# A change to a kernel

A Trainium2 kernel in raw Bass. Each change is traced through the code before it is run; then its result is given, and at the end why.

## The inputs

From the reference program:

~~~python
D_MODEL = 1024
BATCH = 1
SEQ = 256
DEPTH = 2
MIX_WIDTH = D_MODEL
MLA_HEADS = 8
MLA_V = (MIX_WIDTH // 2) // MLA_HEADS
MLA_NOPE = 64
MLA_ROPE = 32
MLA_Q_LORA = D_MODEL // 4
MLA_KV_LORA = D_MODEL // 8
FOX_HEADS = 8
FOX_HEAD_DIM = (MIX_WIDTH // 2) // FOX_HEADS
FOX_W = FOX_HEADS * FOX_HEAD_DIM
IN_SPLITS = (MLA_Q_LORA, MLA_KV_LORA, MLA_ROPE, FOX_W, FOX_W, FOX_W, FOX_HEADS)
IN_COLS = sum(IN_SPLITS)
Q_BLOCK = 128
ROPE_THETA = 10000.0
D_FF = D_MODEL * 7 // 2
N_EXPERTS = 8
TOP_K = 2
EPS = 1e-6
DEPTH_2 = 1
HEAD_DIM = 64
RWKV_HEADS = 8
RWKV_DIM = RWKV_HEADS * HEAD_DIM
LORA_W = 64
LORA_A = 64
LORA_G = 128
RWKV_COLS = 3 * RWKV_DIM + LORA_W + LORA_A + LORA_G
ATTN_PATTERNS = ((128, 1), (512, 4), (2048, 16))
ATTN_HEADS_PER_GROUP = 4
ATTN_HEADS = ATTN_HEADS_PER_GROUP * len(ATTN_PATTERNS)
ATTN_DIM = ATTN_HEADS * HEAD_DIM
ATTN_COLS = 3 * ATTN_DIM
ATTN_OUT_DIM = ATTN_HEADS_PER_GROUP * HEAD_DIM
ROT_DIM = HEAD_DIM // 4
ROPE_THETA_2 = 500000.0
def setup_inputs(seed=0):
    out = dict(first_inputs(seed))
    for name, value in second_inputs(seed + 1).items():
        if name != "x":
            out[name + "_2"] = value
    return out
def setup_inputs(seed=0):
    import zlib
    import numpy as np
    out = dict(_drawn_inputs(seed))
    spreads = {}
    factors = {'q_norm_g': 3.171,
     'norm1_g_2': 2.999,
     'a_gate0_2': 2.722,
     'gn_w_2': 25.458,
     'gn_b_2': 22.396,
     'q_norm_g_2': 6.99,
     'k_norm_g_2': 8.0,
     'b_merge_2': 6.474,
     'b_router_group_2': 33.715,
     'b_router_expert_2': 38.968,
     'norm2_g_2': 7.449}
    for name, (base, spread) in spreads.items():
        noise = np.random.default_rng([zlib.crc32(name.encode()), seed]).standard_normal(out[name].shape)
        drawn = base * np.exp(spread * noise) if base else spread * noise
        out[name] = jnp.asarray(drawn.astype(out[name].dtype))
    for name, factor in factors.items():
        out[name] = (out[name] * factor).astype(out[name].dtype)
    return out
~~~

## The kernel

This version passes the check below. Parts that the changes do not touch are left out, as marked.

~~~python
import itertools
from contextlib import ExitStack, nullcontext
import numpy as np
import concourse.bass as bass
from concourse import mybir
ALU = mybir.AluOpType
ACT = mybir.ActivationFunctionType
F32 = mybir.dt.float32
I32 = mybir.dt.int32
AX = mybir.AxisListType.X
P = 128
D = 1024
# ... lines 13 to 155 left out
class Core:
# ... lines 157 to 171 left out
        self.bank = [ctx.enter_context(nc.psum_tensor(f"bank{i}", [P, 512], F32)) for i in range(8)]
# ... lines 173 to 191 left out
    def close(self):
        for s in self.counters.values():
# ... lines 194 to 210 left out
def keep_warm(k, bank, n):
    ident = k.t("ident")
    for _ in range(n):
        k.nc.tensor.matmul(bank[:, 0:P], ident, ident, start=True, stop=True)
# ... lines 215 to 234 left out
def stage_setup(k, loads, nxt, side):
# ... lines 236 to 241 left out
    with nc.Block() as block:
# ... lines 243 to 266 left out
        def _(pe):
# ... lines 268 to 270 left out
            keep_warm(k, k.bank[7], 32)
# ... lines 272 to 282 left out
    def __init__(self, k, square, groups, bank, lead="ones", count=None):
        self.k, self.square, self.groups, self.bank = k, square, groups, bank
# ... lines 285 to 315 left out
        self.k, self.bank = k, bank
# ... lines 317 to 364 left out
def stage_mixer(k, l, loads, nxt, norm, nxt_norm, side=None):
# ... lines 366 to 369 left out
    with ExitStack() as ctx:
# ... lines 371 to 398 left out
        with nc.Block() as block:
# ... lines 400 to 428 left out
            def _(pe):
# ... lines 430 to 472 left out
                keep_warm(k, k.bank[7], 10 if l else 5)
# ... lines 474 to 597 left out
        with nc.Block() as block:
# ... lines 599 to 602 left out
            def _(pe):
# ... lines 604 to 617 left out
                keep_warm(k, k.bank[6], 6)
                nxt_norm.pe_sum_last(pe)
                keep_warm(k, k.bank[6], 4)
# ... lines 621 to 632 left out
                link(v.tensor_scalar(inverse, group_sums, 1.0 / 512, EPS, ALU.mult, ALU.add))
                v.reciprocal(inverse, inverse).then_inc(*S("var_ready").up())
                dve.wait_ge(*S("lat_root").at(1))
                for n in range(DT):
                    dve.wait_ge(*(S("tile_done").at(n // 2 + 1) if n % 2 == 0 else loads.done(10 + n // 2)))
                    part, share = parts[n % 2], k.mod[:, l, 16 + n:17 + n]
                    v.tensor_tensor(part, out_banks[n % 4], inverse, ALU.mult).then_inc(*S("tile_out").up())
                    dve.wait_ge(*S("tile_out").last())
                    link(v.scalar_tensor_tensor(k.xT[:, n, :], part[:, 0, :], share, k.xT[:, n, :], ALU.mult, ALU.add))
                    v.scalar_tensor_tensor(k.xT[:, n, :], part[:, 1, :], share, k.xT[:, n, :], ALU.mult, ALU.add)\
                        .then_inc(*S("x_out").up())
                    if 1 <= n < DT - 1:
                        nxt_norm.dve_add(dve, n)
        k.close()
def dve_angles(k, link, cos, sin, a, r, freq):
    v = k.nc.vector
    link(v.tensor_copy(a, k.posi[:, :]))
    link(v.tensor_scalar(a, a, freq, None, ALU.mult))
    link(v.tensor_scalar(r, a, float(1 / (2 * np.pi)), 12582912.0, ALU.mult, ALU.add))
    link(v.tensor_scalar(r, r, -12582912.0, None, ALU.add))
    parts = (6.28125, 0.0019350051879882812, 2 * np.pi - 6.28125 - 0.0019350051879882812)
    for part in parts:
        link(v.scalar_tensor_tensor(a, r, -float(part), a, ALU.mult, ALU.add))
    link(v.tensor_scalar(sin[:, :], a, 3.1415925, -3.1415925, ALU.min, ALU.max))
    link(v.tensor_scalar(r, sin[:, :], -1.0, None, ALU.mult))
    link(v.tensor_tensor(r, r, sin[:, :], ALU.max))
    link(v.tensor_scalar(cos[:, :], r, -1.0, float(np.pi / 2), ALU.mult, ALU.add))
def causal_attention(k, kinds, prob, pT, sums, gains, sq, oT):
    nc = k.nc
    S = k.counter
    units = [(kind, qb, h0) for qb in reversed(range(TT)) for kind in range(2) for h0 in (0, 4)]
    N = len(units)
    scores_done, max_ready, exp_done = S("tile_done"), S("max_ready"), S("exp_done")
    prob_ready, turn_done, turn_out = S("prob_ready"), S("turn_done"), S("turn_out")
    o_done, o_out, o_squared = S("o_done"), S("o_out"), S("o_squared")
    probs = [prob[:, i * 1024:(i + 1) * 1024].rearrange("p (h n) -> p h n", h=4) for i in range(2)]
    pairs = [[k.bank[2 * i + b][:, :].rearrange("p (h n) -> p h n", h=2) for b in range(2)] for i in range(2)]
    turned = [pT[:, i, :, :].rearrange("p (b h) n -> p b h n", b=2) for i in range(2)]
    def heads_max(u, b):
        return sums[:, u % 2, 2 * b:2 * b + 2]
    with nc.Block() as block:
        @block.tensor
        def _(pe):
            def scores(u):
                kind, qb, h0 = units[u]
                q, kk, _, rows = kinds[kind]
                nk = P * (qb + 1)
                if u >= 2:
                    pe.wait_ge(*exp_done.at(u - 1))
                for i in range(4):
                    mm = nc.tensor.matmul(pairs[u % 2][i // 2][:, i % 2, 0:nk],
                                          q[0:rows, h0 + i, qb * P:(qb + 1) * P], kk[0:rows, h0 + i, 0:nk],
                                          start=True, stop=True)
                    if i % 2:
                        mm.then_inc(*scores_done.up())
            def turn(u):
                _, qb, _ = units[u]
                pe.wait_ge(*prob_ready.at(u + 1))
                if u >= 1:
                    pe.wait_ge(*turn_out.at(u))
                for kb in range(qb + 1):
                    for i in range(4):
                        mm = nc.tensor.transpose(k.bank[4 + kb][:, i * P:(i + 1) * P],
                                                 probs[u % 2][:, i, kb * P:(kb + 1) * P], k.t("ident"))
                mm.then_inc(*turn_done.up())
            def values(u):
                kind, qb, h0 = units[u]
                v = kinds[kind][2]
                pe.wait_ge(*turn_out.at(u + 1))
                if u >= 2:
                    pe.wait_ge(*o_squared.at(u - 1))
                for i in range(4):
                    half, h = 64 * (i % 2), h0 + i
                    for kb in range(qb + 1):
                        mm = nc.tensor.matmul(k.bank[6 + u % 2][half:half + 64, (i // 2) * P:(i // 2) * P + P],
                                              v[:, kb, h * HD:(h + 1) * HD], turned[u % 2][:, kb, i, :],
                                              start=(kb == 0), stop=(kb == qb))
                mm.then_inc(*o_done.up())
            scores(0)
            scores(1)
# ... lines 713 to 723 stand in the diff
        def _(act):
            def exponents(u):
                _, qb, _ = units[u]
                if u >= 2:
                    act.wait_ge(*turn_done.at(u - 1))
                for i in range(4):
                    if i % 2 == 0:
                        act.wait_ge(*max_ready.at(2 * u + i // 2 + 1))
                    last = nc.scalar.activation(probs[u % 2][:, i, 0:P * (qb + 1)],
                                                pairs[u % 2][i // 2][:, i % 2, 0:P * (qb + 1)], ACT.Exp,
                                                bias=sums[:, u % 2, i:i + 1], accum_out=sums[:, u % 2, 8 + i:9 + i])
                last.then_inc(*exp_done.up())
            def turned_out(u):
                _, qb, _ = units[u]
                act.wait_ge(*turn_done.at(u + 1))
                if u >= 2:
                    act.wait_ge(*o_done.at(u - 1))
                for kb in range(qb + 1):
                    last = nc.scalar.activation(turned[u % 2][:, kb, :, :],
                                                k.bank[4 + kb][:, :].rearrange("p (h n) -> p h n", h=4), ACT.Copy)
                last.then_inc(*turn_out.up())
            def squares(u):
                kind, qb, h0 = units[u]
                t0 = 4 * kind + h0 // 2
                act.wait_ge(*o_out.at(u + 1))
                nc.scalar.activation(sq[:, t0:t0 + 2, qb * P:(qb + 1) * P],
                                     k.bank[6 + u % 2][:, 0:2 * P].rearrange("p (t n) -> p t n", t=2), ACT.Square)\
                    .then_inc(*o_squared.up())
            exponents(0)
            for u in range(N):
                if u >= 3:
                    squares(u - 3)
                if u + 1 < N:
                    exponents(u + 1)
                turned_out(u)
            for u in range(N - 3, N):
                squares(u)
        @block.vector
        def _(dve):
            v = nc.vector
            link = linker(dve, S("dve_step"))
            def masked(u):
                _, qb, _ = units[u]
                for b in range(2):
                    dve.wait_ge(*scores_done.at(2 * u + b + 1))
                    diagonal = pairs[u % 2][b][:, :, qb * P:(qb + 1) * P]
                    link(v.tensor_tensor(diagonal, diagonal, spread(k.t("causal"), 2), ALU.add))
                    v.tensor_reduce(heads_max(u, b), pairs[u % 2][b][:, :, 0:P * (qb + 1)], AX, ALU.max, negate=True)\
                        .then_inc(*max_ready.up())
            def divided(u):
                _, qb, _ = units[u]
                dve.wait_ge(*exp_done.at(u + 1))
                inv = sums[:, u % 2, 16:20]
                s = probs[u % 2][:, :, 0:P * (qb + 1)]
                link(v.reciprocal(inv, sums[:, u % 2, 8:12]))
                v.tensor_tensor(s, s, spread_last(inv, P * (qb + 1)), ALU.mult).then_inc(*prob_ready.up())
            def values_out(u):
                kind, qb, h0 = units[u]
                dve.wait_ge(*o_done.at(u + 1))
                t0 = 4 * kind + h0 // 2
                for i in range(2):
                    last = v.tensor_scalar(oT[:, t0 + i, qb * P:(qb + 1) * P], k.bank[6 + u % 2][:, i * P:(i + 1) * P],
                                           gains(t0 + i), None, ALU.mult)
                last.then_inc(*o_out.up())
            masked(0)
            masked(1)
            for u in range(N):
                divided(u)
                if u + 2 < N:
                    masked(u + 2)
                if u >= 2:
                    values_out(u - 2)
            for u in range(N - 2, N):
                values_out(u)
    k.close()
def stage_dense(k, l, loads, nxt, norm, nxt_norm):
    nc = k.nc
    S = k.counter
    pairs = chunk_order(FFN_CHUNKS)
    where = {key: j for j, key in enumerate(pairs)}
    silu_done, hidden_ready, hidden_used = S("silu_done"), S("hidden_ready"), S("hidden_used")
    with ExitStack() as ctx:
# ... lines 806 to 815 left out
        with nc.Block() as block:
# ... lines 817 to 844 left out
            def _(pe):
                keep_warm(k, k.bank[7], 8)
# ... lines 847 to 875 left out
                keep_warm(k, k.bank[6], 6)
                nxt_norm.pe_sum_last(pe)
                keep_warm(k, k.bank[6], 4)
# ... lines 879 to 909 left out
def stage_route(k, m, norm_gain, shift, norm, loads=None):
# ... lines 911 to 921 left out
    with nc.Block() as block:
# ... lines 923 to 942 left out
        def _(pe):
            pe.wait_ge(*S("router_arrived").at(0))
            keep_warm(k, k.bank[7], 8)
# ... lines 946 to 962 left out
            keep_warm(k, k.bank[5], 10)
# ... lines 964 to 970 left out
            keep_warm(k, k.bank[5], 8)
# ... lines 972 to 1107 left out
        bank = k.bank
# ... lines 1109 to 1241 left out
def stage_blocks(k, m, loads, head, again, family, residual_gate, nxt_norm):
# ... lines 1243 to 1264 left out
    with nc.Block() as block:
# ... lines 1266 to 1281 left out
        def _(pe):
# ... lines 1283 to 1316 left out
            keep_warm(k, k.bank[6], 4)
# ... lines 1318 to 1425 left out
        bank = k.bank
# ... lines 1427 to 1759 left out
def hybrid_front(k, loads, rec, gate, qk, v_tok, dilated, tab2, trig):
# ... lines 1761 to 1799 left out
    with nc.Block() as block:
# ... lines 1801 to 1810 left out
        def _(pe):
# ... lines 1812 to 1849 left out
            keep_warm(k, k.bank[7], 9)
# ... lines 1851 to 2045 left out
def hybrid_attention(k, qk, v_tok, dilated, lent, out, fin):
# ... lines 2047 to 2049 left out
    N = len(units)
# ... lines 2051 to 2056 left out
    with nc.Block() as block:
# ... lines 2058 to 2062 left out
        def _(pe):
# ... lines 2064 to 2082 left out
            def values(i):
                _, hs = units[i]
                half = head_slice(hs % 2)
                pe.wait_ge(*turn_out.at(i + 1))
                if i >= 2:
                    pe.wait_ge(*o_out.at(i - 1))
                for j in range(6):
                    w, kb = j // 2, j % 2
                    mm = nc.tensor.matmul(k.bank[6 + i % 2][half, 0:P],
                                          v_tok[:, kb, (4 * w + hs) * HD:(4 * w + hs + 1) * HD], pT[i % 2][:, j, :],
                                          start=(j == 0), stop=(j == 5))
                mm.then_inc(*o_done.up())
            scores(0)
            scores(1)
            for i in range(N):
                if i + 2 < N:
                    scores(i + 2)
                if i == 0:
                    keep_warm(k, k.bank[7], 7)
                if i == N - 1:
                    keep_warm(k, k.bank[0], 4)
                turn(i)
                if i >= 1:
                    values(i - 1)
            values(N - 1)
        @block.scalar
        def _(act):
# ... lines 2110 to 2123 left out
            for i in range(N):
                if i + 1 < N:
# ... lines 2126 to 2128 left out
        def _(dve):
# ... lines 2130 to 2156 left out
            for i in range(N):
                divided(i)
                if i + 2 < N:
# ... lines 2160 to 2162 left out
            for i in range(N - 2, N):
# ... lines 2164 to 2301 left out
class Recurrence:
# ... lines 2303 to 2309 left out
    def scan(self, loads):
# ... lines 2311 to 2349 left out
        def values(c):
            def pick(rows, n):
                d, i = n // 4, n % 4
                if d:
                    return self.v_back[rows, i, c * C:(c + 1) * C]
                return self.v[rows, i, c * C:(c + 1) * C]
            return pick
        def product(bank, a, b, first=True, last=True):
# ... lines 2358 to 2388 left out
        with nc.Block() as block:
            @block.tensor
            def _(pe):
                def fill(p, i):
# ... lines 2393 to 2396 left out
                    source = (values(c), of(cut(kt, c)), of(cut(bt, c)))[kind]
# ... lines 2398 to 2786 left out
~~~

## The check

Each version is built for the chip and then run in the instruction-level simulator with its race detector on. The run must end, and the outputs must be finite and agree with the reference within bounds. A version can fail by a data race, a semaphore race, a deadlock, NaN or inf, wrong values, a read of memory that it has not written, or a refusal by the build. The simulator fills memory that was never written with NaN and refuses most reads of bytes that still belong to an earlier tile.

## Change 1, to the kernel above

~~~diff
--- before.py
+++ after.py
@@ -713,11 +713,14 @@
             for u in range(N):
                 if u + 2 < N:
                     scores(u + 2)
-                if u == N - 1:
-                    keep_warm(k, k.bank[0], 5)
+                if u >= N - 2:
+                    keep_warm(k, k.bank[0], 2)
+                    values(u - 1)
+                    keep_warm(k, k.bank[0], 2)
                 turn(u)
-                if u >= 1:
+                if 1 <= u < N - 2:
                     values(u - 1)
+            keep_warm(k, k.bank[0], 4)
             values(N - 1)
             keep_warm(k, k.bank[0], 4)
         @block.scalar
~~~

### Trace

1. The diff has one hunk, in the PE loop of `causal_attention`.
   - `if u == N - 1: keep_warm(k, k.bank[0], 5)` becomes, for `u >= N - 2`, two warm matmuls on bank 0, `values(u - 1)`, and two more warm matmuls, all before `turn(u)`.
   - The later `values(u - 1)` is limited to `1 <= u < N - 2`.
   - A `keep_warm(k, k.bank[0], 4)` is added before `values(N - 1)`.
   - Touched: bank 0 columns 0:128, banks 6 and 7, and the waits on `turn_out` and `o_squared`. No semaphore is added.

2. Sizes. SEQ 256 and P 128 give two query blocks, so `units` has 2·2·2 = 8 entries and N = 8. Units 0..3 have qb = 1 and units 4..7 have qb = 0. `pairs[0]` is banks 0 and 1, and `pairs[1]` is banks 2 and 3. Units 0, 2, 4 and 6 therefore keep their scores in banks 0 and 1. Turns use banks 4 and 5; values use 6 and 7.

3. Is every `values` still issued once? Trips 1..5 issue values(0)..values(4) after the turn. Trips 6 and 7 issue values(5) and values(6) before it, and the tail issues values(7). The order of increments on `o_done` is unchanged, so the counts hold.

4. Can the earlier values(5) deadlock?
   - It waits on `turn_out.at(6)`, which is turned_out(5). That needs `turn_done.at(6)`, already issued as turn(5), and `o_done.at(4)`, from values(3).
   - It also waits on `o_squared.at(4)`, which is squares(3) in ACT trip 6. That needs `o_out.at(4)` from values_out(3) in DVE trip 5, whose `o_done.at(4)` is met. Nothing there needs turn(6).

5. values(6) in trip 7 waits on `turn_out.at(7)`, which needs turn(6), issued in trip 6. It also waits on `o_squared.at(5)`, which is squares(4) in ACT trip 7, ahead of turned_out(7). That needs values_out(4) in DVE trip 6, after divided(6), which needs only exponents(6). No cycle forms. values(7) needs squares(5) in the ACT tail, fed by values_out(5) in DVE trip 7, which is also reachable.

6. Who owns bank 0 at the first warm matmuls of trip 6? scores(6) was issued in PE trip 4 and wrote `pairs[0]`, head 0 at columns 0:128 of bank 0. Its readers are masked(6) on DVE and exponents(6) on ACT. The warm matmul writes `bank[:, 0:P]` with `start=True`, exactly the columns of head 4·(h0/4)+0 of unit 6.

7. Is masked(6) finished? DVE issues masked(6) in trip 4, then divided(5) in trip 5. turn(5) waited on `prob_ready.at(6)`, incremented by divided(5). The Trainium skill calls the VectorE queue strict FIFO, and divided(5) is a later instruction there, so masked(6) is behind this wait.

8. Is exponents(6) finished? Listing what PE has waited for before trip 6:
   - scores(7): `exp_done.at(6)`, which is exponents(5).
   - turn(5): `prob_ready.at(6)`, which rests on exponents(5), and `turn_out.at(5)`, which is turned_out(4).
   - values(4): `turn_out.at(5)` and `o_squared.at(3)`. The latter is squares(2), in ACT trip 5.

   ACT trip 5 runs squares(2), exponents(6), turned_out(5). The latest ACT instruction PE has seen is squares(2), immediately before exponents(6). No wait covers `exp_done` 7.

9. The first `keep_warm(k, k.bank[0], 2)` of trip 6 has no wait of its own. ACT may be reading `pairs[0][0][:, 0, 0:128]` for `ACT.Exp` at that time, or may not have begun. The write and the read touch the same bytes from two engines. The Trainium skill's PSUM page says that a TensorE write and a ScalarE access in one bank and quadrant at once raise a collision. If the warm write wins, the exponent reads identity products in place of scores.

10. The second warm pair of trip 6 follows values(5), which waited on `turn_out.at(6)`. turned_out(5) comes after exponents(6) on ACT's FIFO, so that pair is ordered. In trip 7 and the tail, turn(6) has waited on `prob_ready.at(7)`, and divided(6) waited on `exp_done.at(7)`. Those writes land in a bank with no reader left. The old placement at u == 7 had this cover as well.

11. Weighing. Deadlock and semaphore counts close. What stays open is PE's first two matmuls of trip 6 against exponents(6) on bank 0, unordered on every schedule. Wrong values would be its consequence, but the race detector should meet the unordered pair first. The forecast is a data race.

Verdict before the run: it fails with a data race (chance of passing: 3 in 100).

### Result

The version failed with a data race.

~~~text
PsumBankConflict: PSUM bank conflict (core 0): PE WRITE(bank0) and the earlier Activation READ(bank0) both use PSUM bank 0, partitions 0-31, and nothing orders them: the earlier instruction is Activation instruction #107 and engine PE is only synchronized with Activation instructions through #105.
Prior Instruction I-1046 : ACT Activation out=[dt.float32@score0_set+2304:[[4096, 128], [1, 128]], dt.float32@sums0_set+9:[[48, 128], [1, 1]]] in=[dt.float32@bank0_set+256:[[512, 128], [1, 128]], dt.float32@sums0_set+1:[[48, 128], [1, 1]], 1, 0] func=ActivationFunctionType.Exp 
Current Instruction I-932 :  PE Matmult out=[dt.float32@bank0_set:[[512, 128], [1, 128]]] in=[dt.float32@tab_sb_set:[[1027, 128], [1, 128]], dt.float32@tab_sb_set:[[1027, 128], [1, 128]]] start_tensor_calc=True stop_tensor_calc=True tile_size=(128, 128) tile_position=(0, 0) 
~~~

## Trying a fix

Steps 8 and 9 found this fault. I-932 is the unguarded `keep_warm(k, k.bank[0], 2)` of trip 6. I-1046, Activation #107, is exponents(6), head 1; PE has seen ACT only through #105, which matches squares(2). A wait for the seventh `exp_done` increment supplies the order.

~~~diff
--- before.py
+++ after.py
@@ -715,4 +715,5 @@
                     scores(u + 2)
                 if u >= N - 2:
+                    pe.wait_ge(*exp_done.at(N - 1))
                     keep_warm(k, k.bank[0], 2)
                     values(u - 1)
~~~

The wait puts both bank 0 readers in exponents(6) before the first warm write; masked(6) precedes them through `max_ready`. The new risk is a cycle, but exponents(6) needs turn(4), scores(6) through masked(6), squares(2) and turned_out(4), all fed by PE work issued before trip 6. In trip 7 the wait is already met. No increment is added, so counts stay. The remaining risk is a fault that the first hid around values(5) or values(6); steps 4 and 5 hold. Chance of passing: 95 in 100.

The patched version passed the check.

The run confirms that the fault is gone and that no deadlock followed in the simulator; the patched version was not run on a chip. The patch cures the fault: the wait makes both bank 0 readers finish first. It gives up only the overlap of trip 6's first warm pair with exponents(6), since `values(5)` already waits for the later turned_out(5). Moving that pair behind `values(u - 1)` would need no new wait.

## Why change 1 failed

By the Trainium skill's PSUM page, a TensorE write and a ScalarE read must be ordered by bank and quadrant, whatever columns each touches. Before the change the bank 0 warm matmuls stood only in trip 7 and after `values(N - 1)`, in both places after turn(6) had waited on `prob_ready.at(7)`, behind `exp_done.at(7)`.

On a chip, harm comes when the accesses overlap: a collision error and wrong reads. An early warm write would also replace head 0's scores.

The trace in hindsight. The forecast was right. Step 8 decided it by listing PE's waits and ending at squares(2), "immediately before exponents(6)". Step 9 named head 0's overlapping bytes, while the message reports head 1's read in the same bank; both belong to exponents(6), and step 9 also cited the bank and quadrant rule. Recounting confirms that step 10's `turn_out.at(6)` and `prob_ready.at(7)` cover the later bank 0 writes. The patched version keeps the early `values(5)` and `values(6)` and all the warm matmuls, so its pass supports the no-deadlock findings of steps 4 and 5. The definitions of `TT` and of the counters' `at` and `up` stand in left-out lines; the trace read them from their use, and the message agrees with that reading.

To carry over. When dummy matmuls are moved to an earlier loop trip or ahead of a call that waits, list each other engine's last earlier access, read or write, to their PSUM bank, in whichever trip that engine issues it. Check that PE has already waited, directly or through other waits, on a compute instruction or a drain of that engine at or after that access, whatever columns are written.
